# A change to a kernel

A Trainium2 kernel in raw Bass. Each change is traced through the code before it is run; then its result is given, and at the end why.

## The inputs

From the reference program:

~~~python
D_MODEL = 1024
BATCH = 1
SEQ = 512
DEPTH = 1
HG_HEADS = 8
HG_DK = 128
HG_DV = D_MODEL // HG_HEADS
HG_KWIDTH = HG_HEADS * HG_DK
HG_VWIDTH = HG_HEADS * HG_DV
HG_CHUNK = 64
AT_Q_HEADS = 16
AT_KV_HEADS = 4
AT_HEAD_DIM = D_MODEL // AT_Q_HEADS
AT_GROUP = AT_Q_HEADS // AT_KV_HEADS
WINDOW = 128
AT_BLOCK = WINDOW
AT_QWIDTH = AT_Q_HEADS * AT_HEAD_DIM
AT_KVWIDTH = AT_KV_HEADS * AT_HEAD_DIM
N_EXPERTS = 32
TOP_K = 4
D_FF_EXPERT = D_MODEL
SWIGLU_LIMIT = 7.0
SWIGLU_ALPHA = 1.702
MOE_BLOCK = 128
NORM_EPS = 1e-5
IN_SIZES = (HG_KWIDTH, HG_KWIDTH, HG_KWIDTH, HG_VWIDTH, HG_VWIDTH, AT_QWIDTH, AT_KVWIDTH, AT_KVWIDTH, D_MODEL, D_MODEL)
IN_WIDTH = sum(IN_SIZES)
IN_SPLITS = tuple(int(c) for c in np.cumsum(IN_SIZES)[:-1])
kernel_name = 'hybrid_hgrn2_swa_moe_encoder_block'
_drawn_inputs = setup_inputs
def setup_inputs(seed: int = 0) -> dict:
    key = jax.random.key(seed)
    ks = jax.random.split(key, 16)
    f32 = jnp.float32
    def nrm(k, shape, scale):
        return scale * jax.random.normal(k, shape, f32)
    x = jax.random.normal(ks[0], (BATCH, SEQ, D_MODEL), f32)
    norm_mix_gain = 1.0 + nrm(ks[1], (DEPTH, D_MODEL), 0.01)
    w_in = nrm(ks[2], (DEPTH, D_MODEL, IN_WIDTH), D_MODEL ** -0.5)
    hg_lb_fwd = nrm(ks[3], (DEPTH + 1, HG_KWIDTH), 0.1)
    hg_lb_bwd = nrm(ks[4], (DEPTH + 1, HG_KWIDTH), 0.1)
    hg_norm_gain = 1.0 + nrm(ks[5], (DEPTH, HG_DV), 0.01)
    attn_sink = nrm(ks[6], (DEPTH, AT_Q_HEADS), 0.5)
    w_out = nrm(ks[7], (DEPTH, D_MODEL, D_MODEL), D_MODEL ** -0.5)
    norm_ffn_gain = 1.0 + nrm(ks[8], (DEPTH, D_MODEL), 0.01)
    w_router = nrm(ks[9], (DEPTH, D_MODEL, N_EXPERTS), D_MODEL ** -0.5)
    b_router = nrm(ks[10], (DEPTH, N_EXPERTS), 0.01)
    w_up_gate = nrm(ks[11], (DEPTH, N_EXPERTS, D_MODEL, 2 * D_FF_EXPERT), D_MODEL ** -0.5)
    b_up_gate = nrm(ks[12], (DEPTH, N_EXPERTS, 2 * D_FF_EXPERT), 0.01)
    w_down = nrm(ks[13], (DEPTH, N_EXPERTS, D_FF_EXPERT, D_MODEL), D_FF_EXPERT ** -0.5)
    b_down = nrm(ks[14], (DEPTH, N_EXPERTS, D_MODEL), 0.01)
    final_norm_gain = 1.0 + nrm(ks[15], (D_MODEL,), 0.01)
    return {'x': x, 'norm_mix_gain': norm_mix_gain, 'w_in': w_in, 'hg_lb_fwd': hg_lb_fwd,
            'hg_lb_bwd': hg_lb_bwd, 'hg_norm_gain': hg_norm_gain, 'attn_sink': attn_sink,
            'w_out': w_out, 'norm_ffn_gain': norm_ffn_gain, 'w_router': w_router,
            'b_router': b_router, 'w_up_gate': w_up_gate, 'b_up_gate': b_up_gate,
            'w_down': w_down, 'b_down': b_down, 'final_norm_gain': final_norm_gain}
def setup_inputs(seed=0):
    import zlib
    import numpy as np
    out = dict(_drawn_inputs(seed))
    spreads = {}
    factors = {'hg_lb_fwd': 3.345,
     'hg_lb_bwd': 3.364,
     'hg_norm_gain': 2.938,
     'b_up_gate': 8.0,
     'b_down': 8.0,
     'final_norm_gain': 5.719}
    for name, (base, spread) in spreads.items():
        noise = np.random.default_rng([zlib.crc32(name.encode()), seed]).standard_normal(out[name].shape)
        drawn = base * np.exp(spread * noise) if base else spread * noise
        out[name] = __import__('jax').numpy.asarray(drawn.astype(out[name].dtype))
    for name, factor in factors.items():
        out[name] = (out[name] * factor).astype(out[name].dtype)
    return out
~~~

## The kernel

This version passes the check below. Parts that the changes do not touch are left out, as marked.

~~~python
from contextlib import ExitStack
import numpy as np
import concourse.bass as bass
from concourse import mybir
F32, F32R, BF16 = mybir.dt.float32, mybir.dt.float32r, mybir.dt.bfloat16
I32, U32 = mybir.dt.int32, mybir.dt.uint32
ALU, ACT, AX = mybir.AluOpType, mybir.ActivationFunctionType, mybir.AxisListType
P = 128
T, D = 512, 1024
NT, KD = T // P, D // P
NH = 8
CH = 64
NCH = T // CH
QH, KVH, DH = 16, 4, 64
WIN = 128
# ... lines 16 to 22 stand in the diff
NBC = 1 << NBC_BITS
MAXOVER = (T * TOPK - 1) // BLK
LATE = (NE - 2, NE - 1)
LIMIT, ALPHA = 7.0, 1.702
S_LIMIT = float(ALPHA * LIMIT / (1.0 + np.exp(-ALPHA * LIMIT)))
# ... lines 28 to 36 left out
K_ID, K_TF, K_TB, K_KF, K_KB, K_REL, K_SL, K_IO, K_LT, K_ON, K_CD, K_P1, K_EPS, K_SE, K_AS, K_TH, K_END = np.cumsum(
    [0, P, P, P, T, T, 3 * P, QH, NE * NBC, P, P, NE * (NB - 1), 1, 1, NE, NT * TOPK, NB - 1]).tolist()
R_LF, R_LB, R_NG, R_FG, R_END = 0, 16, 32, 40, 48
def constants():
    c = np.zeros((P, K_END + D), np.float32)
    i, s = np.arange(P), np.arange(P)[:, None]
    c[:, K_ID:K_TF] = np.eye(P)
    same = (i[None] // CH) == (s // CH)
    c[:, K_TF:K_TB] = same & (s <= i[None])
# ... lines 46 to 63 left out
def build(nc, x, norm_mix_gain, w_in, hg_lb_fwd, hg_lb_bwd, hg_norm_gain, attn_sink, w_out,
# ... lines 65 to 73 left out
    def sb(name, shape, dt=F32):
        size = int(np.prod(shape[1:])) * (2 if dt == BF16 else 4)
        t = nc.alloc_sbuf_tensor_at(name, shape, dt, offset=at[0])
        at[0] += -(-size // 32) * 32
        return t
    cst = sb("cst", [P, K_END])
# ... lines 80 to 130 left out
    assert at[0] <= 229368, at[0]
# ... lines 132 to 135 left out
    wraw = sb("wraw", [P, RAW, 2 * FF])
    wH = sb("wH", [P, SPLIT, 2 * FF], F32R)
    wL = sb("wL", [P, SPLIT, 2 * FF], F32R)
    assert at[0] == front_work
    mTL = sb("mTL", [P, KD, T], F32R)
# ... lines 141 to 147 stand in the diff
    ixg = sb("ixg", [P, 2], I32)
    ixs = sb("ixs", [P, 2], I32)
    ixq = sb("ixq", [P, 2], I32)
# ... lines 151 to 161 left out
    assert at[0] <= att_work
# ... lines 163 to 189 left out
    hot0 = sb("hot0", [P, NT, BLK])
    assert at[0] <= 229368, at[0]
    at[0] = front_work
    hot_col = sb("hot_col", [P, NT * TOPK, NE * NBC], F32R)
    at[0] = front_work
    hot_one = sb("hot_one", [P, NT * TOPK, NE], F32R)
    assert at[0] <= keep_work
    at[0] = att_work
    hot_slot = sb("hot_slot", [P, NT * TOPK, P], F32R)
    xTH = sb("xTH", [P, KD, BLK], F32R)
    xTL = sb("xTL", [P, KD, BLK], F32R)
    assert at[0] <= mid_top
    ovf = sb("ovf", [P, 4, NE * (NB - 1)])
    assert at[0] <= mid_top + KD * NE * 4
    at[0] = front_work
    ucl = sb("ucl", [P, FF]); sg = sb("sg", [P, FF]); actv = sb("actv", [P, FF])
    ysb_at = at[0]
    ysb = sb("ysb", [P, D])
    assert at[0] <= keep_work
    at[0] = ngain_at
    xg = sb("xg", [P, D])
    aTH = sb("aTH", [P, KD, BLK], F32R)
# ... lines 212 to 218 stand in the diff
    bd_at = at[0]
    bd = sb("bd", [P, D], F32R)
    assert at[0] <= att_work + NT * TOPK * P * 4
    at[0] = bd_at
    bdraw = sb("bdraw", [P, D])
    at[0] = att_work + NT * TOPK * P * 4 + 2 * KD * BLK * 4
    dg = sb("dg", [P, TOPK, P])
    assert at[0] <= mid_top
# ... lines 227 to 232 left out
    assert at[0] <= 229368, at[0]
# ... lines 234 to 236 left out
    assert at[0] <= att_work
    at[0] = front_work
    yk3a = sb("yk3a", [P, TOPK - 1, D])
    assert at[0] <= ysb_at
# ... lines 241 to 243 left out
    empty_all = sb("empty_all", [P, NE * NBC])
    tabf_all = sb("tabf_all", [P, NE * NBC])
# ... lines 246 to 250 left out
    nc_psum = nc.alloc_psum_tensor("psum", [P, 8 * 512], F32)
    bank = [nc_psum[:, i * 512:(i + 1) * 512] for i in range(8)]
    def sem(name):
        return nc.alloc_semaphore(name)
    def sems(name, n):
# ... lines 256 to 261 stand in the diff
        nc.tensor.matmul(ps, lh, rh, start=start, stop=False)
        nc.tensor.matmul(ps, lh, rl, start=False, stop=False)
        return nc.tensor.matmul(ps, ll, rh, start=False, stop=stop)
# ... lines 265 to 288 left out
    b_in, b_step = sem("b_in"), sem("b_step")
    top_ready, rT_done, rT_ready, wr_in, lg_done, r_step, rexp_ready = sem("top_ready"), sem("rT_done"), sem("rT_ready"), sem("wr_in"), sem("lg_done"), sem("r_step"), sem("rexp_ready")
    hot0_ready, pos_free = sem("hot0_ready"), sem("pos_free")
    tri_wr_ready, mask_ready, pos_done, place_ready = sem("tri_wr_ready"), sem("mask_ready"), sem("pos_done"), sem("place_ready")
# ... lines 293 to 296 left out
    ix_ready, xg_in, xg_zero = sem("ix_ready"), sem("xg_in"), sem("xg_zero")
    xT_done, xTh_ready, xTl_ready = sem("xT_done"), sem("xTh_ready"), sem("xTl_ready")
    ucl_ready, sg_ready, act_ready = sem("ucl_ready"), sem("sg_ready"), sem("act_ready")
    aT_done, aTh_ready, aTl_ready = sem("aT_done"), sem("aTh_ready"), sem("aTl_ready")
    y_ready, y_out = sem("y_ready"), sem("y_out")
    zeros_out, gate_out, ixq_ready, gs_in = sem("zeros_out"), sem("gate_out"), sem("ixq_ready"), sem("gs_in")
# ... lines 303 to 320 left out
    def first(i):
        return isinstance(i, int) and i == 0
    def wait_split(eng, k, b):
        eng.wait_ge(p_lo, BODY * k + (b + 1))
    def high(act, k, b):
# ... lines 326 to 328 left out
        nc.scalar.activation(wH[:, b % SPLIT, :], raw(b), ACT.Copy).then_inc(p_hi, 1)
# ... lines 330 to 356 left out
    hu = nc_psum[:, 0:4 * 512]
    ybank = nc_psum[:, 4 * 512:6 * 512]
    with nc.Block() as block:
        @block.sync
        def _(sp):
            sp.dma_start(cst[:, K_ID:K_TF], consts[:, K_ID:K_TF]).then_inc(id_in, 16)
# ... lines 363 to 366 left out
            for j in range(NT):
                sp.dma_start(xt[:, j, :], x[0, j * P:(j + 1) * P, :]).then_inc(x_in[j], 16)
                if j == 0:
                    sp.dma_start(cst[:, K_P1:], consts[:, K_P1:K_END]).then_inc(eps_in, 16)
            def load_block(slot, col, free):
                src = w_in_t[:, :, bass.ds(col, P)] if not isinstance(col, int) else w_in_t[:, :, col:col + P]
                if free is not None:
                    sp.wait_ge(fraw_in[slot], 16)
                    sp.wait_ge(w_lo, free)
                sp.dma_start(fraw[:, slot, :, :], src).then_inc(fraw_in[slot], 16)
# ... lines 377 to 380 left out
            sp.dma_start(cst[:, K_TF:K_P1], consts[:, K_TF:K_P1]).then_inc(cst_in, 16)
# ... lines 382 to 385 left out
            with sp.Fori(1, NH) as h:
                sp.dma_start(yd[bass.ds(h * (T * TOPK // NH), T * TOPK // NH), :].rearrange("(a p) d -> p a d", p=P),
                             consts[:, K_END:].unsqueeze(1).to_broadcast([P, T * TOPK // NH // P, D])).then_inc(zeros_out, 16)
                for b in range(8):
                    col = sp.snap(h * P + block_cols[b])
                    load_block(b % 4, col, sp.to_reg(8 * h + (PRE_B + b - 3)))
            d_src0 = w_out.rearrange("(q k p) n -> q p k n", p=P, k=2)
            def load_piece(k, b, src):
                if b >= RAW:
                    wait_split(sp, k, b - RAW)
                elif not first(k):
                    wait_split(sp, k - 1, b + BODY - RAW)
                sp.dma_start(raw(b) if len(src.shape) == 2 else raw(b).rearrange("p (k n) -> p k n", k=2), src).then_inc(wraw_in[b % RAW], 16)
            def up_src(e, p):
                return w_up_gate[0][bass.ds(e, 1), p * P:(p + 1) * P, :].rearrange("o p n -> (o p) n")
            def down_src(e, q):
                return w_down[0][bass.ds(e, 1), q * 2 * P:(q + 1) * 2 * P, :].rearrange("o (k p) n -> p (o k) n", p=P)
            sp.wait_ge(w_lo, PRE_B + 8 * NH)
            for q in range(2):
                load_piece(0, q, d_src0[q])
            sp.wait_ge(proj_done, PRE_G + 8 * NH)
            for q in range(2, 4):
# ... lines 408 to 414 stand in the diff
            sp.dma_start(wr[:, :, :], w_router[0].rearrange("(k p) n -> p k n", p=P)).then_inc(wr_in, 16)
# ... lines 416 to 421 stand in the diff
            def rows_out(j):
                sp.wait_ge(xr_ready, j + 1)
                sp.dma_start(x2d[j * P:(j + 1) * P, :], xr[:, j % 2, :]).then_inc(x2_out[j % 2], 16)
            sp.wait_ge(b_step, BIAS_STEPS)
            for p in (2, 3):
                load_piece(0, 4 + p, up_src(0, p))
            rows_out(0)
            rows_out(1)
            rows_out(2)
# ... lines 431 to 436 stand in the diff
                load_piece(0, 4 + p, up_src(0, p))
            load_piece(1, 0, up_src(1, 0))
            rows_out(3)
# ... lines 440 to 449 left out
            sp.wait_ge(y_out, 16 * LATE[0])
# ... lines 451 to 458 left out
            sp.wait_ge(p_used, used((NE - 1, 8), 4))
            sp.dma_start(yk3b[:, :], yd_t[NT - 1][:, TOPK - 1, :]).then_inc(yk_in[NT - 1], 16)
            load_rows(2, (NE, 3))
# ... lines 462 to 467 stand in the diff
                    load_piece(i + 1, q, down_src(e, q))
            run_overflow(sp, overflow, needs_code=True)
# ... lines 470 to 476 left out
        def _(pe):
            pe.wait_ge(id_in, 16)
            pe.wait_ge(vec_in, 64)
            nc.tensor.transpose(bank[0][:, 0:R_END], rows[:, :], cst[0:R_END, K_ID:K_ID + R_END]).then_inc(vecT_done, 1)
# ... lines 481 to 487 left out
            def project_cols(g, slot, by_tile, ready, bank_sem, bank_n):
# ... lines 489 to 524 left out
            def output(h):
# ... lines 526 to 530 left out
                for j in range(NT):
                    for qd, S, d in ((qdF, SF, 0), (qdB, SB, 1)):
                        for c in range(2):
                            n = 2 * j + c
                            tok, half = slice(n * CH, (n + 1) * CH), bank[6][c * CH:(c + 1) * CH, j * P:(j + 1) * P]
# ... lines 536 to 539 left out
            def scores(h, us):
# ... lines 541 to 543 left out
                for u in us:
# ... lines 545 to 550 left out
                    half = slice(a * DH, (a + 1) * DH)
                    nc.tensor.matmul(bank[4 + a][:, 0:len(tiles) * P], aqT[half, n * P:(n + 1) * P],
                                     kcur[half, tiles[0] * P:(tiles[-1] + 1) * P], start=True, stop=True).then_inc(s_done, 1)
# ... lines 554 to 679 left out
            def turn_rows(j):
                pe.wait_ge(h_ready, 2 * j + 2)
                for half in range(2):
                    if j:
                        pe.wait_ge(rT_ready, 2 * (j - 1) + half + 1)
# ... lines 685 to 687 left out
            def logits(j):
                pe.wait_ge(rT_ready, 2 * j + 2)
                pe.wait_ge(tri_wr_ready, 2)
# ... lines 691 to 697 left out
            def positions(j):
                pe.wait_ge(mask_ready, j + 1)
                pe.wait_ge(tri_wr_ready, 1)
# ... lines 701 to 774 left out
            def x_part(i):
                pe.wait_ge(xg_in, 16 * i)
                for b_ in range(2):
                    for k in range(4 * b_, 4 * b_ + 4):
                        last = nc.tensor.transpose(bank[6 + b_][:, (k % 4) * BLK:(k % 4 + 1) * BLK], xg[0:BLK, k * P:(k + 1) * P], ident[0:BLK, 0:BLK])
                    last.then_inc(xT_done, 1)
# ... lines 781 to 787 stand in the diff
                    pe.wait_ge(b_step, BIAS_STEPS)
# ... lines 789 to 795 stand in the diff
                for p in range(8):
                    if first(i):
                        pe.wait_ge(xTl_ready, p + 1)
                    wait_split(pe, k, b0 + p)
# ... lines 800 to 806 stand in the diff
                    if turn_last and p == 1:
                        a_part(i - 1, 2 * i + KD)
                    if isinstance(i, int) and i == NE - 1 and p == 4:
# ... lines 810 to 816 left out
            def a_part(i, x_before):
                pe.wait_ge(act_ready, i + 1)
                pe.wait_ge(xTl_ready, x_before)
                if not first(i):
                    pe.wait_ge(aTl_ready, 2 * i)
                if isinstance(i, int) and i == NE - 1:
                    pe.wait_ge(gt_step, 3)
                for b_ in range(2):
                    for k in range(4 * b_, 4 * b_ + 4):
                        last = nc.tensor.transpose(bank[6 + b_][:, (k % 4) * BLK:(k % 4 + 1) * BLK], actv[0:BLK, k * P:(k + 1) * P], ident[0:BLK, 0:BLK])
                    last.then_inc(aT_done, 1)
            def down_part(i, over=False, turn_next=False, high_=aTH, low_=aTL):
# ... lines 829 to 835 left out
                for q in range(4):
                    wait_split(pe, k, b0 + q)
                    slot = (b0 + q) % SPLIT
# ... lines 839 to 854 left out
            down_part(NE - 1, high_=xTH, low_=xTL)
            def combine(c, j, start, stop):
                for n in range(2):
                    cols = slice(n * 512, (n + 1) * 512)
                    ps, rows_of = bank[TILE_BANK[j] + n], place[0:BLK, c, j * P:(j + 1) * P]
                    nc.tensor.matmul(ps, rows_of, yH[c][0:BLK, cols], start=start, stop=False)
                    last = nc.tensor.matmul(ps, rows_of, yL[c][0:BLK, cols], start=False, stop=stop)
# ... lines 862 to 867 left out
            def last_tile(ks):
                for k in ks:
                    rows_of = yk3a[:, k, :] if k < TOPK - 1 else yk3b[:, :]
                    for n in range(2):
                        nc.tensor.matmul(bank[TILE_BANK[NT - 1] + n], dg[:, k, :], rows_of[:, n * 512:(n + 1) * 512],
# ... lines 873 to 879 stand in the diff
            down_bias(0)
            down_bias(1)
            pe.wait_ge(place_set, 8 + TOPK)
# ... lines 883 to 894 left out
            def overflow(i):
# ... lines 896 to 901 left out
                pe.wait_ge(place_set, 4 * (i - LATE[0]) + (4 + TOPK))
                pe.wait_ge(yL_ready, i - LATE[0] + 1)
# ... lines 904 to 907 left out
        def _(act):
# ... lines 909 to 916 left out
            for j in range(NT):
# ... lines 918 to 920 left out
                A(stat[:, 8 + j:9 + j], stat[:, j:j + 1], ACT.Sqrt, scale=1.0 / D, bias=eps).then_inc(sd0, 1)
            def split_ws(b, slot, raw_slot, raw_n, used):
# ... lines 923 to 925 left out
                A(wsH[:, slot, :, :], fraw[:, raw_slot, :, :], ACT.Copy).then_inc(w_hi, 1)
# ... lines 927 to 978 left out
            def norm_sqrt(h):
                act.wait_ge(oms_ready, h + 1)
                A(orow[:, 4:8], orow[:, 8:12], ACT.Sqrt, scale=1.0 / P, bias=eps).then_inc(osd_ready, 1)
# ... lines 982 to 1071 left out
            for k in range(4, KD):
                merged_high(k)
            def bias_high(n):
# ... lines 1075 to 1081 stand in the diff
            def row_squares(j):
                act.wait_ge(h_ready, 2 * j + 2)
                if j >= 2:
                    act.wait_ge(x2_out[j % 2], 16)
                A(xr[:, j % 2, :], hres[:, j, :], ACT.Square, accum_out=stat[:, 16 + j:17 + j]).then_inc(sd1, 1)
            def row_sqrt(j):
                act.wait_ge(sd1, 2 * j + 1)
                A(stat[:, 24 + j:25 + j], stat[:, 16 + j:17 + j], ACT.Sqrt, scale=1.0 / D, bias=eps).then_inc(sd1, 1)
            def rows_turned(j):
                for half in range(2):
                    act.wait_ge(rT_done, 2 * j + half + 1)
                    if j == 0 and half == 0:
                        act.wait_ge(wo_done, 3)
                    A(rT[:, 4 * half:4 * half + 4, j * P:(j + 1) * P],
                      bank[half].rearrange("p (k t) -> p k t", k=4), ACT.Copy).then_inc(rT_ready, 1)
# ... lines 1097 to 1110 left out
            def gate_exps():
                act.wait_ge(top_ready, NT + 1)
                for j in range(NT):
                    A(gst[:, j, 0:4], v8[:, j, 0:4], ACT.Exp, bias=gst[:, j, 4:5], accum_out=gst[:, j, 5:6]).then_inc(rexp_ready, 1)
# ... lines 1115 to 1121 left out
            def x_high(i, last_up):
                for b_ in range(2):
# ... lines 1124 to 1126 left out
                    A(xTH[:, 4 * b_:4 * b_ + 4, :], bank[6 + b_][:, 0:4 * BLK].rearrange("p (k s) -> p k s", k=4), ACT.Copy).then_inc(xTh_ready, 1)
# ... lines 1128 to 1134 left out
            def silu(i, over=False):
# ... lines 1136 to 1138 left out
                A(sg[0:BLK, :], hu[0:BLK, 0:FF], ACT.Silu, scale=ALPHA).then_inc(sg_ready, 1)
            def y_evac(i, over=False):
                act.wait_ge(p_used, used(down_at(i, over), 4))
                if not first(i):
                    act.wait_ge(y_out, 16 * i)
                A(ysb[0:BLK, :], ybank[0:BLK, :], ACT.Copy).then_inc(y_ready, 1)
            def y_gated(i, over=False):
                c = late(i)
                act.wait_ge(p_used, used(down_at(i, over), 4))
                act.wait_ge(gs_in, 16 * (i - LATE[0] + 1))
# ... lines 1149 to 1151 left out
                A(yH[c][0:BLK, :], pair(Y_BANK.get(i, 4) if isinstance(i, int) else 4)[0:BLK, :], ACT.Copy,
                  scale=gs[0:BLK, c:c + 1]).then_inc(yH_ready, 1)
# ... lines 1154 to 1206 left out
            def overflow(i):
# ... lines 1208 to 1215 left out
                act.wait_ge(x_ready, NT * (i - LATE[0]))
# ... lines 1217 to 1219 left out
            for j in range(NT):
# ... lines 1221 to 1223 left out
                A(stat[:, 40 + j:41 + j], stat[:, 32 + j:33 + j], ACT.Sqrt, scale=1.0 / D, bias=eps).then_inc(sd2, 1)
        @block.vector
        def _(dve):
# ... lines 1227 to 1242 left out
            V.tensor_tensor(lbs[:, 5, :], lbs[:, 2, :], lbs[:, 3, :], ALU.add).then_inc(lb_step, 1)
# ... lines 1244 to 1248 left out
            for t, (m, a) in ((fa, (-0.5, 0.5)), (fb_, (0.5, 0.5)), (fn, (0.25, -0.25)), (fk, (-0.25, 0.25))):
                V.tensor_scalar(t[:, :], lbs[:, 7, :], m, a, ALU.mult, ALU.add).then_inc(lb_step, 1)
# ... lines 1251 to 1278 left out
            def states(h, d):
# ... lines 1280 to 1292 left out
                for s in range(6):
                    n, b = (2 + s, 1 + s) if d == 0 else (5 - s, 6 - s)
                    dve.wait_ge(st_ready, n0 + (s + 2))
                    V.scalar_tensor_tensor(out=S[:, n, :], in0=S[:, b, :], scalar=dc[:, b:b + 1], in1=S[:, n, :],
                                           op0=ALU.mult, op1=ALU.add).then_inc(st_ready, 1)
            def softmax_front(h, us):
                for u in us:
# ... lines 1300 to 1307 left out
                    V.scalar_tensor_tensor(out=sbuf_s[:, a, 0:w], in0=cst[:, K_REL + c0:K_REL + c0 + w],
                                           scalar=cst[:, bass.ds(2 * h + (K_SL + a), 1)], in1=bank[4 + a][:, 0:w],
                                           op0=ALU.mult, op1=ALU.add).then_inc(s_ready, 1)
# ... lines 1311 to 1322 left out
            def gate(h, d):
# ... lines 1324 to 1328 left out
                V.tensor_scalar(f[:, :], th[:, :], fa[:, col], fb_[:, col], ALU.mult, ALU.add).then_inc(f_ready, 1)
                V.tensor_scalar(k[:, :], th[:, :], fn[:, col], fk[:, col], ALU.mult, ALU.add).then_inc(k_ready, 1)
            def cumulate(h, d):
# ... lines 1332 to 1336 left out
                V.tensor_tensor_scan(th[:, ::step], cst[:, K_KF:K_KB] if d == 0 else cst[:, K_KB:K_REL][:, ::-1],
                                     f[:, ::step], 0.0, ALU.mult, ALU.add).then_inc(cum_ready, 1)
# ... lines 1339 to 1342 left out
            def token_tile(h, j):
# ... lines 1344 to 1348 left out
                V.scalar_tensor_tensor(out=G1[:, j, :], in0=tht[:, j, 0, :], scalar=1.0, in1=bank[j % 2][:, P:2 * P],
                                       op0=ALU.add, op1=ALU.mult).then_inc(ts_free, 1)
                dve.wait_ge(ts_free, 4 * h + j + 1)
                V.scalar_tensor_tensor(out=G1[:, j, :], in0=tht[:, j, 1, :], scalar=1.0, in1=G1[:, j, :],
                                       op0=ALU.add, op1=ALU.mult).then_inc(G1_step, 1)
# ... lines 1354 to 1359 left out
            def norm_stats(h):
                dve.wait_ge(osq_ready, h + 1)
                V.tensor_reduce(orow[:, 8:12], ogt[:, :, :], AX.X, ALU.add).then_inc(oms_ready, 1)
            def gated_output(h):
# ... lines 1364 to 1373 left out
                V.tensor_tensor(m, m, ogt[:, :, :], ALU.add).then_inc(mg_ready, 1)
            def sink_sum(h, part):
                if part == 0:
                    dve.wait_ge(nm_ready, 8 * h + 8)
                    V.tensor_tensor(att[:, 24:32].rearrange("p (n a) -> p n a", a=2),
                                    att[:, 8:16].rearrange("p (n a) -> p n a", a=2),
                                    sinkb[:, bass.ds(2 * h, 2)].unsqueeze(1).to_broadcast([P, NT, 2]), ALU.add).then_inc(l_step, 1)
                else:
                    dve.wait_ge(se_ready, h + 1)
                    dve.wait_ge(p_ready, 8 * h + 8)
                    V.tensor_tensor(att[:, 40:48], att[:, 32:40], att[:, 16:24], ALU.add).then_inc(l_step, 1)
                    dve.wait_ge(l_step, 3 * h + 2)
                    V.reciprocal(att[:, 48:56], att[:, 40:48]).then_inc(l_step, 1)
            def gated_attention(h):
# ... lines 1388 to 1394 left out
                V.scalar_tensor_tensor(out=attn1[:, :, :], in0=tht[:, :, 2, :], scalar=1.0, in1=attn1[:, :, :],
                                       op0=ALU.add, op1=ALU.mult).then_inc(att_step, 1)
                dve.wait_ge(att_step, 2 * h + 2)
                V.tensor_copy(merged[:, :, bass.ds(h * P, P)], attn1[:, :, :]).then_inc(ma_ready, 1)
# ... lines 1399 to 1438 left out
            def low_piece(k, b):
                dve.wait_ge(p_hi, BODY * k + (b + 1))
                V.tensor_tensor(wL[:, b % SPLIT, :], raw(b), wH[:, b % SPLIT, :].bitcast(F32),
# ... lines 1442 to 1457 left out
            merged_low(4)
            low_piece(0, 2)
            merged_low(5)
# ... lines 1461 to 1471 stand in the diff
                ins.then_inc(r_step, 1)
                step[0] += 1
                dve.wait_ge(r_step, step[0])
            def add_rows(j):
# ... lines 1476 to 1480 left out
                for n in range(2):
                    hs = hres[:, j, n * 512:(n + 1) * 512]
                    V.tensor_tensor(hs, hs, bank[2 * j + n], ALU.add).then_inc(h_ready, 1)
# ... lines 1484 to 1492 left out
            def route(j):
# ... lines 1494 to 1504 left out
                with nc.allow_low_precision(reason="a sum of zeros and at most one one"):
                    V.tensor_reduce(msk[:, j, :], oh[:, j, :, :].rearrange("p k e -> p e k"), AX.X, ALU.add).then_inc(mask_ready, 1)
# ... lines 1507 to 1553 left out
            V.scalar_tensor_tensor(out=colf[:, :].rearrange("p (j k) -> p j k", j=NT), in0=idf[:, :, 0:TOPK], scalar=float(NBC),
                                   in1=blk_[:, :].rearrange("p (j k) -> p j k", j=NT), op0=ALU.mult,
                                   op1=ALU.add).then_inc(place_ready, 1)
# ... lines 1557 to 1593 left out
            def gates_and_overflow():
# ... lines 1595 to 1602 left out
                chain(V.tensor_tensor(ovf[:, 0, :].rearrange("p (e b) -> p e b", b=NB - 1),
                                      msum[:, :].unsqueeze(2).to_broadcast([P, NE, NB - 1]),
                                      cst[:, K_TH:K_END].unsqueeze(1).to_broadcast([P, NE, NB - 1]), ALU.is_gt))
                chain(V.memset(ovf[:, 1, :], 1.0))
                chain(V.tensor_tensor_scan(ovf[:, 2, :], ovf[:, 1, :], ovf[:, 0, :], 0.0, ALU.mult, ALU.add))
                chain(V.tensor_copy(ovc[:, 0:1], ovf[:, 2, NE * (NB - 1) - 1:]))
                chain(V.scalar_tensor_tensor(out=ovf[:, 3, :], in0=ovf[:, 2, :], scalar=cst[:, K_P1:K_P1 + 1], in1=ovf[:, 0, :],
                                             op0=ALU.is_equal, op1=ALU.mult))
                chain(V.tensor_tensor(ovf[:, 1, :], ovf[:, 3, :], cst[:, K_CD:K_CD + NE * (NB - 1)], ALU.mult))
                chain(V.tensor_reduce(ovc[:, 1:2], ovf[:, 1, :], AX.X, ALU.add))
                chain(V.tensor_copy(ovi[:, 0:1], ovc[:, 1:2]))
                V.tensor_copy(regs_in[:, 0:1], ovc[:, 0:1]).then_inc(over_ready, 1)
            def x_low(i):
                for b_ in range(2):
                    dve.wait_ge(xTh_ready, 2 * i + (KD - 2 + b_ + 1))
                    V.tensor_tensor(xTL[:, 4 * b_:4 * b_ + 4, :], bank[6 + b_][:, 0:4 * BLK].rearrange("p (k s) -> p k s", k=4),
                                    xTH[:, 4 * b_:4 * b_ + 4, :].bitcast(F32), ALU.subtract).then_inc(xTl_ready, 1)
            def a_low(i, high_=aTH, low_=aTL):
                for b_ in range(2):
                    dve.wait_ge(aTh_ready, 2 * i + b_ + 1)
                    V.scalar_tensor_tensor(out=low_[:, 4 * b_:4 * b_ + 4, :],
                                           in0=bank[6 + b_][:, 0:4 * BLK].rearrange("p (k s) -> p k s", k=4), scalar=1.0 / ALPHA,
                                           in1=high_[:, 4 * b_:4 * b_ + 4, :].bitcast(F32), op0=ALU.mult,
                                           op1=ALU.subtract).then_inc(aTl_ready, 1)
            def clip_up(i, over=False):
# ... lines 1628 to 1636 stand in the diff
                V.scalar_tensor_tensor(out=actv[0:BLK, :], in0=sg[0:BLK, :], scalar=S_LIMIT, in1=ucl[0:BLK, :], op0=ALU.min,
                                       op1=ALU.mult).then_inc(act_ready, 1)
            for b in (10, 11):
# ... lines 1640 to 1679 left out
            def y_low(i):
                c = late(i)
                dve.wait_ge(yH_ready, i - LATE[0] + 1)
# ... lines 1683 to 1685 left out
            def gather_sum(j):
                dve.wait_ge(yk_in[j], 16)
                for k in range(TOPK):
                    if k:
                        dve.wait_ge(sum_step, TOPK * j + k)
                    V.scalar_tensor_tensor(out=hres[:, j, :], in0=yk(j)[:, k, :], scalar=gates[:, j, k:k + 1], in1=hres[:, j, :],
                                           op0=ALU.mult, op1=ALU.add).then_inc(sum_step, 1)
            def add_late(j, n):
# ... lines 1694 to 1696 left out
                V.tensor_tensor(hres[:, j, :], hres[:, j, :], pair(TILE_BANK[j]), ALU.add).then_inc(x_ready, 1)
# ... lines 1698 to 1706 left out
            def overflow(i, code):
# ... lines 1708 to 1720 left out
                dve.wait_ge(place_set, 4 * (i - LATE[0]) + (1 + TOPK))
                V.tensor_scalar(tokf[:, 1:2], tokf[:, 0:1], -0.5 * T, None, ALU.add).then_inc(place_set, 1)
                dve.wait_ge(place_set, 4 * (i - LATE[0]) + (2 + TOPK))
                for n in range(2):
                    V.tensor_scalar(place[:, 0, n * NE * NBC:(n + 1) * NE * NBC], cst[:, K_IO:K_LT], tokf[:, n:n + 1],
                                    cst[:, K_ON:K_ON + 1], ALU.is_equal, ALU.mult).then_inc(place_set, 1)
# ... lines 1727 to 1740 left out
        def _(gp):
            G = nc.gpsimd
            G.memset(scF[:, :, :], 0.0).then_inc(zeroed, 1)
            G.memset(scB[:, :, :], 0.0).then_inc(zeroed, 1)
            gp.wait_ge(bc_in, 32)
            G.tensor_scalar(nsink[:, :], sinkb[:, :], -1.0, None, ALU.mult).then_inc(nsink_ready, 1)
# ... lines 1747 to 1752 left out
            def decayed(h, d):
# ... lines 1754 to 1758 left out
                G.tensor_tensor(qd[:, :], qp[:, :], qd[:, :], ALU.mult).then_inc(qk_ready, 1)
                G.tensor_tensor(ki[:, :], k[:, :], ki[:, :], ALU.mult).then_inc(qk_ready, 1)
            def kv_of(h):
# ... lines 1762 to 1764 left out
                src = kdup[:, kv, :] if isinstance(h, int) else kdup[:, bass.ds(kv, 1), :].rearrange("p o t -> p (o t)")
                G.tensor_copy(kcur[:, :], src).then_inc(kcur_ready, 1)
                if not first(h):
                    gp.wait_ge(att_done, 4 * h)
                G.tensor_copy(vcur[:, :, :], av[:, :, bass.ds(kv * DH, DH)]).then_inc(vcur_ready, 1)
            def head(h, is_first, is_last):
                decayed(h, 0)
                decayed(h, 1)
                for j in range(NT):
                    gp.wait_ge(G1_step, 4 * h + j + 1)
                    G.tensor_tensor(G1[:, j, :], G1[:, j, :], gainq[:, :], ALU.mult).then_inc(G1_ready, 1)
# ... lines 1776 to 1780 left out
                G.tensor_tensor(ss[:, :, :], scF[:, :, :], scB[:, :, :], ALU.add).then_inc(ss_ready, 1)
# ... lines 1782 to 1785 left out
            gp.wait_ge(mg_ready, NH)
            G.tensor_copy(tri[:, :, :], cst[:, K_LT:K_CD].rearrange("p (a s) -> p a s", a=2)).then_inc(tri_wr_ready, 1)
# ... lines 1788 to 1793 stand in the diff
            gp.wait_ge(xg_zero, 1)
            gp.wait_ge(tab_ready, 2)
            gp.wait_ge(x2_out[0], 32)
            gp.wait_ge(x2_out[1], 32)
            last_token, last_assignment = gp.to_reg(T - 1), gp.to_reg(TOPK * T - 1)
            def gather(i, code):
                gp.wait_ge(xT_done, 2 * i)
                src = tab[:, code, :] if isinstance(code, int) else tab[:, bass.ds(code, 1), :].rearrange("p o c -> p (o c)")
                G.tensor_copy(ixg[:, :], src).then_inc(ix_ready, 1)
                n = i if isinstance(i, int) else gp.to_reg(i)
                gp.wait_ge(x2_out[0], 32)
                gp.wait_ge(ix_ready, n)
                gp.indirect_dma_start(xg[0:BLK, :], None, x2d, bass.IndirectOffsetOnAxis(ap=ixg[0:BLK, 0:1], axis=0),
                                      bounds_check=last_token, oob_is_err=False).then_inc(xg_in, 16)
            def scatter(i, code):
                src = tab[:, code, :] if isinstance(code, int) else tab[:, bass.ds(code, 1), :].rearrange("p o c -> p (o c)")
                n, last = (i + 1, 16 * i) if isinstance(i, int) else (gp.to_reg(i + 1), gp.to_reg(16 * i))
                gp.wait_ge(tab_ready, 2)
                gp.wait_ge(y_ready, n)
                if not first(i):
                    gp.wait_ge(y_out, last)
                G.tensor_copy(ixs[:, :], src).then_inc(ixs_ready, 1)
                gp.wait_ge(tab_ready, 2)
# ... lines 1817 to 1829 stand in the diff
                dyn = not isinstance(i, int)
                src = tab[:, bass.ds(code, 1), :].rearrange("p o c -> p (o c)") if dyn else tab[:, code, :]
                landed, first_, combined = [gp.to_reg(v) if dyn else v for v in (16 * m, m + 1, NT * (m - 1))]
# ... lines 1833 to 1835 left out
                if dyn:
                    gp.wait_ge(gs_in, landed)
                    gp.wait_ge(comb_done, combined)
                G.tensor_copy(ixq[:, :], src).then_inc(ixq_ready, 1)
                gp.wait_ge(gate_out, 16)
                gp.wait_ge(ixq_ready, first_)
                gp.indirect_dma_start(gs[0:BLK, c:c + 1], None, gate_of, bass.IndirectOffsetOnAxis(ap=ixq[0:BLK, 1:2], axis=0),
                                      bounds_check=last_assignment, oob_is_err=False).then_inc(gs_in, 16)
                if dyn:
                    return
                G.tensor_scalar(tokf[:, 0:1], ixq[:, 0:1], 1.0, None, ALU.mult).then_inc(place_set, 1)
                gp.wait_ge(place_set, 4 * m + 1)
                G.tensor_scalar(tokf[:, 1:2], tokf[:, 0:1], -0.5 * T, None, ALU.add).then_inc(place_set, 1)
                gp.wait_ge(place_set, 4 * m + 2)
                for n in range(2):
                    G.tensor_scalar(place[:, c, n * NE * NBC:(n + 1) * NE * NBC], cst[:, K_IO:K_LT], tokf[:, n:n + 1],
                                    cst[:, K_ON:K_ON + 1], ALU.is_equal, ALU.mult).then_inc(place_set, 1)
                gp.wait_ge(place_set, 4 * m + 4)
                gp.wait_ge(gs_in, 16 * m + 16)
            for i in LATE:
                late_block(i, NBC * i)
            gp.wait_ge(over_ready, 1)
            for k in range(TOPK):
                G.tensor_scalar(dg[:, k, :], ident, gates[:, NT - 1, k:k + 1], cst[:, K_ON:K_ON + 1], ALU.mult,
                                ALU.mult).then_inc(place_set, 1)
            gp.wait_ge(y_out, 16 * LATE[0])
            def overflow(i, code):
# ... lines 1863 to 1868 stand in the diff
                G.memset(ixq[:, :], 0).then_inc(xg_zero, 1)
                gp.wait_ge(xg_zero, 3)
            run_overflow(gp, overflow, needs_code=True, ahead=all_blocks)
_INS = ['x', 'norm_mix_gain', 'w_in', 'hg_lb_fwd', 'hg_lb_bwd', 'hg_norm_gain', 'attn_sink', 'w_out',
        'norm_ffn_gain', 'w_router', 'b_router', 'w_up_gate', 'b_up_gate', 'w_down', 'b_down', 'final_norm_gain']
# ... lines 1874 to 1885 left out
~~~

## The check

Each version is built for the chip and then run in the instruction-level simulator with its race detector on. The run must end, and the outputs must be finite and agree with the reference within bounds. A version can fail by a data race, a semaphore race, a deadlock, NaN or inf, wrong values, a read of memory that it has not written, or a refusal by the build. The simulator fills memory that was never written with NaN and refuses most reads of bytes that still belong to an earlier tile. The race detector takes semaphore waits and drains, with what follows from them, as order. Queue order serves between TensorE's matmuls and transposes, except in the row-tile case below; on another engine it does not order a compute instruction's write after an earlier compute instruction's read, whatever the distance. It also counts as data races, when nothing orders them, two engines on one PSUM bank and 32-partition quadrant, reads included; two matmuls from different row tiles of one tiling mode into one bank and quadrant; and two Pool instructions in which different Q7 cores both read or both write the same 16 partitions, the cores being counted from each operand's start partition. A wait on an engine's compute instruction covers its earlier compute instructions. Most reads of SBUF or PSUM bytes last written under another tensor's name are refused, padding included.

## Change 1, to the kernel above

~~~diff
--- before.py
+++ after.py
@@ -16,7 +16,7 @@
 NE, TOPK, FF = 32, 4, 1024
 RAW, SPLIT = 6, 4
 BODY = 12
-BIAS_STEPS = 6
+BIAS_STEPS = 5
 BLK = 96
 NB = -(-T // BLK)
 NBC_BITS = (NB - 1).bit_length()
@@ -141,7 +141,8 @@
     assert at[0] <= keep_work
     at[0] = keep_work
     hres = sb("hres", [P, NT, D])
-    bias = sb("bias", [3 * NE, 2 * FF], BF16)
+    bias = sb("bias", [3 * NE, FF], BF16)
+    brow = sb("brow", [P, FF // 2])
     gd3 = sb("gd3", [P, NT, 3 * NE])
     tab = sb("tab", [P, NE * NBC, 2], I32)
     sel = sb("sel", [3 * NE, P], BF16)
@@ -212,7 +213,7 @@
     aTL = sb("aTL", [P, KD, BLK], F32R)
     assert at[0] <= att_work
     at[0] = small_top + 4 * 2 * FF * 4
-    braw = sb("braw", [3 * NE, 2 * FF])
+    braw = sb("braw", [3 * NE, FF])
     assert at[0] <= small_top + RAW * 2 * FF * 4
     at[0] = att_work
     place = sb("place", [P, 2, T], F32R)
@@ -256,6 +257,8 @@
         return [sem(f"{name}{i}") for i in range(n)]
     ident = cst[:, K_ID:K_TF]
     eps = cst[:, K_EPS:K_EPS + 1]
+    assert K_TF + FF <= K_SL
+    bias_u = cst[:, K_TF:K_TF + FF]
     gain_ffn = [vecs[:, R_FG + k:R_FG + k + 1] for k in range(KD)]
     gain_mix = [vecs[:, R_NG + k:R_NG + k + 1] for k in range(KD)]
     def mm3(ps, lh, ll, rh, rl, start, stop):
@@ -408,7 +411,7 @@
                 load_piece(0, q, d_src0[q])
             sp.wait_ge(p_lo, 2)
             for r in range(3):
-                sp.dma_start(braw[r * NE:(r + 1) * NE, :], b_up_gate[0]).then_inc(b_in, 16)
+                sp.dma_start(braw[r * NE:(r + 1) * NE, :], b_up_gate[0, :, 0:FF]).then_inc(b_in, 16)
             sp.wait_ge(mg_ready, NH)
             for j in range(NT):
                 sp.dma_start(hres[:, j, :], x[0, j * P:(j + 1) * P, :]).then_inc(h_in, 16)
@@ -416,6 +419,13 @@
             sp.dma_start(brb[:, :], b_router.to_broadcast([P, NE])).then_inc(wr_in, 16)
             sp.dma_start(ngain[:, :], norm_ffn_gain.to_broadcast([P, D])).then_inc(wr_in, 16)
             sp.dma_start(fgain[:, :], final_norm_gain.rearrange("(a n) -> a n", a=1).to_broadcast([P, D])).then_inc(wr_in, 16)
+            def load_bias_row(i, e):
+                if not first(i):
+                    sp.wait_ge(b_step, BIAS_STEPS + 2 * i)
+                for n in range(2):
+                    cols = slice(FF + n * FF // 2, FF + (n + 1) * FF // 2)
+                    sp.dma_start(brow[32 * n:32 * n + 1, :], b_up_gate[0][bass.ds(e, 1), cols]).then_inc(b_in, 16)
+            load_bias_row(0, 0)
             sp.wait_ge(mT_done, KD)
             for p in (0, 1, 4, 5):
                 load_piece(0, 4 + p, up_src(0, p))
@@ -431,6 +441,7 @@
             def load_body(e, begun=0):
                 for p in range(begun, 8):
                     load_piece(e, p, up_src(e, p))
+                load_bias_row(e, e)
                 for q in range(4):
                     load_piece(e, 8 + q, down_src(e - 1, q))
             for p in range(6, 8):
@@ -462,6 +473,7 @@
             def overflow(i, code):
                 e = nc.s_assert_within(code >> NBC_BITS, 0, NE - 1, skip_runtime_bounds_check_because="codes are below NE * NBC")
                 sp.wait_ge(x_ready, NT)
+                load_bias_row(i, e)
                 for p in range(8):
                     load_piece(i, 4 + p, up_src(e, p))
                 for q in range(4):
@@ -781,7 +793,7 @@
             def up_part(i, over=False, turn_last=False):
                 k, b0 = up_at(i, over)
                 if not first(i):
-                    pe.wait_ge(ucl_ready, i)
+                    pe.wait_ge(ucl_ready, 2 * i - 1)
                     pe.wait_ge(sg_ready, i)
                 pe.wait_ge(sel_ready, i + 1)
                 if first(i):
@@ -789,7 +801,7 @@
                     pe.wait_ge(rT_ready, 2 * NT)
                     pe.wait_ge(top_ready, NT)
                     pe.wait_ge(pos_free, 1)
-                for n in range(4):
+                for n in range(2):
                     nc.tensor.matmul(bank[n][0:BLK, :], sel[:, 0:BLK], bias[:, n * 512:(n + 1) * 512], start=True, stop=False)
                 if not first(i):
                     pe.wait_ge(xTl_ready, 2 * i + KD)
@@ -800,7 +812,7 @@
                     slot = (b0 + p) % SPLIT
                     for n in range(4):
                         cols = slice(n * 512, (n + 1) * 512)
-                        last = mm3(bank[n][0:BLK, :], xTH[:, p, :], xTL[:, p, :], wH[:, slot, cols], wL[:, slot, cols], False, p == 7)
+                        last = mm3(bank[n][0:BLK, :], xTH[:, p, :], xTL[:, p, :], wH[:, slot, cols], wL[:, slot, cols], n >= 2 and p == 0, p == 7)
                     last.then_inc(p_used, 1)
                     if first(i) and p == 2:
                         table()
@@ -873,7 +885,7 @@
                                          start=k == 0, stop=False)
             pe.wait_ge(place_set, 8)
             pe.wait_ge(yL_ready, 1)
-            pe.wait_ge(ucl_ready, NE)
+            pe.wait_ge(ucl_ready, 2 * NE - 1)
             combine(0, 0, True, False)
             combine(0, 1, True, False)
             pe.wait_ge(bd_step, 4)
@@ -1075,7 +1087,8 @@
                 left = (3 - n) * NE
                 if n == 0:
                     act.wait_ge(b_in, 16 * 3)
-                act.wait_ge(b_step, 2 * n + 1)
+                else:
+                    act.wait_ge(b_step, 2 * n)
                 A(bias[0:left, :], braw[0:left, :], ACT.Copy).then_inc(b_step, 1)
             for n in range(3):
                 bias_high(n)
@@ -1461,11 +1474,9 @@
             merged_low(6)
             low_piece(0, 3)
             merged_low(7)
-            dve.wait_ge(b_in, 16 * 3)
-            V.tensor_scalar(braw[:, FF:2 * FF], braw[:, FF:2 * FF], 1.0, None, ALU.add).then_inc(b_step, 1)
             for n in range(2):
                 left = (2 - n) * NE
-                dve.wait_ge(b_step, 2 * n + 2)
+                dve.wait_ge(b_step, 2 * n + 1)
                 V.tensor_tensor(braw[0:left, :], braw[0:left, :], bias[0:left, :], ALU.subtract).then_inc(b_step, 1)
             step = [0]
             def chain(ins):
@@ -1628,9 +1639,13 @@
                 dve.wait_ge(p_used, used(up_at(i, over), 8))
                 if not first(i):
                     dve.wait_ge(act_ready, i)
-                V.tensor_scalar(ucl[0:BLK, :], hu[0:BLK, FF:2 * FF], 1.0 + LIMIT, 1.0 - LIMIT, ALU.min, ALU.max).then_inc(ucl_ready, 1)
+                dve.wait_ge(b_step, BIAS_STEPS + 2 * i + 2)
+                V.scalar_tensor_tensor(out=ucl[0:BLK, :], in0=hu[0:BLK, FF:2 * FF], scalar=1.0, in1=bias_u[0:BLK, :], op0=ALU.add,
+                                       op1=ALU.add).then_inc(ucl_ready, 1)
+                dve.wait_ge(ucl_ready, 2 * i + 1)
+                V.tensor_scalar(ucl[0:BLK, :], ucl[0:BLK, :], 1.0 + LIMIT, 1.0 - LIMIT, ALU.min, ALU.max).then_inc(ucl_ready, 1)
             def swiglu(i):
-                dve.wait_ge(ucl_ready, i + 1)
+                dve.wait_ge(ucl_ready, 2 * i + 2)
                 dve.wait_ge(sg_ready, i + 1)
                 if not first(i):
                     dve.wait_ge(aT_done, 2 * i)
@@ -1788,6 +1803,16 @@
             gp.wait_ge(wr_in, 64)
             G.tensor_tensor(wr[:, :, :], wr[:, :, :], vecs[:, R_FG:R_FG + KD].unsqueeze(2).to_broadcast([P, KD, NE]),
                             ALU.mult).then_inc(tri_wr_ready, 1)
+            def spread_bias(i):
+                rows_in, added = (16 * 3 + 32 * (i + 1), 2 * i - 1) if isinstance(i, int) else (gp.to_reg(32 * i + (16 * 3 + 32)), gp.to_reg(2 * i - 1))
+                gp.wait_ge(b_step, BIAS_STEPS)
+                gp.wait_ge(b_in, rows_in)
+                if not first(i):
+                    gp.wait_ge(ucl_ready, added)
+                for n in range(2):
+                    G.partition_broadcast(bias_u[0:BLK, n * (FF // 2):(n + 1) * (FF // 2)], brow[32 * n:32 * n + 1, :],
+                                          BLK).then_inc(b_step, 1)
+            spread_bias(0)
             gp.wait_ge(xr_ready, NT)
             G.memset(xg[:, :], 0.0).then_inc(xg_zero, 1)
             G.memset(gs[:, :], 0.0).then_inc(xg_zero, 1)
@@ -1817,13 +1842,18 @@
                 gp.wait_ge(ixs_ready, i + 1)
                 gp.indirect_dma_start(yd, bass.IndirectOffsetOnAxis(ap=ixs[0:BLK, 1:2], axis=0), ysb[0:BLK, :], None,
                                       bounds_check=last_assignment, oob_is_err=False).then_inc(y_out, 16)
-            for i in range(1, 4):
-                gather(i, NBC * i)
+            gather(1, NBC)
+            gather(2, NBC * 2)
+            spread_bias(1)
+            gather(3, NBC * 3)
+            spread_bias(2)
             gp.wait_ge(zeros_out, 16 * NH)
             scatter(0, 0)
             with gp.Fori(2, NE - 2) as i:
                 gather(i + 2, NBC * (i + 2))
+                spread_bias(i + 1)
                 scatter(i - 1, NBC * (i - 1))
+            spread_bias(NE - 1)
             scatter(LATE[0] - 1, NBC * (LATE[0] - 1))
             def late_block(i, code):
                 c, m = late(i), i - LATE[0]
@@ -1863,6 +1893,7 @@
                 code = gp.snap(code)
                 gp.wait_ge(comb_done, NT * (i - (NE - 1)))
                 gather(i, code)
+                spread_bias(i)
                 late_block(i, code)
             def all_blocks():
                 gp.wait_ge(tab_ready, 4)
~~~

### Trace

1. The hunks in order.
 - `BIAS_STEPS` goes from 6 to 5.
 - `bias` halves to [96, FF] BF16, and `brow` [P, 512] F32 is new.
 - `braw` halves to [96, FF].
 - `bias_u` is a view of `cst[:, K_TF:K_TF + FF]`.
 - SP: the three `braw` DMAs take columns 0:FF. `load_bias_row` adds two row DMAs on `b_in`, called for block 0, in `load_body` and in `overflow`.
 - PE: the `ucl_ready` waits become 2i-1 and 2NE-1. The bias matmul covers banks 0 and 1 only, and banks 2 and 3 start at p == 0.
 - ACT: `bias_high` waits are renumbered.
 - DVE: the plus-one step goes, the residual waits are renumbered, and `clip_up` becomes two instructions with two `ucl_ready` increments.
 - Pool: `spread_bias` adds two `partition_broadcast` per block, each incrementing `b_step`.

2. Space. `bias` was 2048 x 2 = 4096 B per partition. It is now 1024 x 2 = 2048 B, and `brow` adds 512 x 4 = 2048 B. The sum is unchanged, so every later offset in that run stays. `braw` only shrinks.

3. The `cst` view. Offsets are K_TF 128, K_TB 256, K_KF 384, K_KB 896, K_REL 1408 and K_SL 1792. `bias_u` covers 128 to 1151, so the assert holds (1152 <= 1792). It takes the triangles, K_KF and half of K_KB. The printed readers of K_KF and K_KB are the DVE scans, which precede `mg_ready` = NH. Pool waits for that value before `tri` is made, hence before `spread_bias(0)`. `ident` at 0 to 127 and the K_LT range lie outside. Readers of the triangles are in lines left out.

4. Does the renumbered residual chain close? ACT n=0 waits `b_in` 48 and gives `b_step` 1. DVE n=0 waits 1 and gives 2. ACT n=1 waits 2 and gives 3. DVE n=1 waits 3 and gives 4. ACT n=2 waits 4 and gives 5. That equals `BIAS_STEPS`, and `sel` times the three stacked terms still gives the gate bias.

5. PSUM starts. In `up_part`, n = 0 and 1 open with the `sel` matmul and continue with start False. For n = 2 and 3, `n >= 2 and p == 0` sets start on the first of the three products; `mm3` passes False to the next two. No stale accumulation remains. Before these writes PE has waited `ucl_ready` 2i-1, the first `clip_up` instruction of block i-1, which is the only one reading `hu[0:BLK, FF:2 * FF]`. For i=1 that is 1, for i=31 it is 61. The second instruction reads and writes only `ucl`.

6. `clip_up` operands: in0 is PSUM, in1 is SBUF, both from partition 0, so only one tensor input comes from PSUM. The value is (u + 1) + b, clamped to [1-7, 1+7], the same quantity as before. The in-place second instruction waits `ucl_ready` 2i+1, and `swiglu` waits 2i+2. Values agree.

7. The steady state of `brow` and `bias_u`. `spread_bias(0)` waits `b_in` 48 + 32 = 80 and raises `b_step` to 7. `load_bias_row(1, 1)` waits 5 + 2 = 7, so row 0 has been read before it is overwritten. `spread_bias(1)` waits `b_in` 112 and `ucl_ready` 1, so `bias_u` has been read. Block 15: SP waits 35, Pool waits `b_in` 560 and `ucl_ready` 29, DVE waits 37. Block 31: SP waits 67, Pool waits 1072 and 61, DVE waits 69. From block 1 onward, each pair of row DMAs is issued only after Pool has consumed the previous total, so no later increment can stand in for an earlier one.

8. Could the new waits lock? In the Pool loop, trip i runs gather(i+2), `spread_bias(i+1)`, scatter(i-1). The spread needs row i+1, which SP issues after the eight up pieces of block i+1. Those pieces need down pieces of block i-1 consumed, and `y_evac(i-1)` needs scatter(i-2), from the previous trip. `y_evac(i)` needs scatter(i-1) but comes after down(i), later than those up pieces. No cycle shows in the printed lines; the ACT body is left out.

9. `partition_broadcast` reads one partition of `brow` at 0 or 32 and writes 96 partitions from 0; both calls write disjoint columns. It touches SBUF only, which is legal for GpSimd.

10. The remaining place is the start of `b_in`. The three `braw` DMAs raise it to 48, and ACT waits with `act.wait_ge(b_in, 16 * 3)` at n == 0. The new `load_bias_row(0, 0)` adds 32 more on the same semaphore. Is it held back until ACT has passed that wait? For i = 0 `first(i)` is true, so its own `b_step` wait is skipped. Between the `braw` DMAs and the call, SP has `sp.wait_ge(mg_ready, NH)` and then DMAs to `hres`, `wr`, `brb`, `ngain` and `fgain`, with no wait on `b_in` or `b_step`. `mg_ready` comes from DVE's `gated_output`; it neither follows the landing of `braw` nor ACT's `bias_high`, which ACT runs after all of `merged_high`.

11. Do queue rules order the five DMAs? The Trainium skill's DMA page states that completion is not FIFO per issuing engine, and that two DMAs in flight sharing one semaphore can fill each other's count. A one-partition `brow` load runs on its own choice of engines, and HWDGE posts the unused part of its 16 at once. So the threshold 48 can be met by, for example, two `braw` completions and one `brow` completion, while the third 32-row copy of `braw` is still landing. ACT would then read it too early. The old code issued exactly three DMAs on `b_in` for the whole kernel, so 48 was a full total; now the possible total before the wait is 80.

12. Forecast. The first fault is at ACT's `b_in` wait of 48: different sets of increments can meet it, and no printed line on SP separates the two groups. This is structural on every schedule, though the data itself may well arrive in time. The detector should report it as a semaphore race ahead of any data race on `braw` that follows from it. Values, space and the steady-state handshakes look sound.

Verdict before the run: it fails with a semaphore race (chance of passing: 10 in 100).

### Result

The version failed with a semaphore race.

~~~text
SemaphoreRace: Activation (I-3999) waits for semaphore $193 b_in >= 48, which can be met by SP (I-321) (incremented it to 16), SP (I-322) (incremented it to 32), SP (I-323) (incremented it to 48) and also by SP (I-323) (incremented it to 48), SP (I-333) (incremented it to 64), SP (I-334) (incremented it to 80): on hardware the wait may pass after either.
~~~

## Trying a fix

Step 10 found it: I-3999 is ACT's `b_in` wait for 48, I-321 to I-323 are the `braw` copies, and I-333 and I-334 are the row copies of `load_bias_row(0, 0)`. The call must follow `bias_high(0)`; SP's existing `b_step` wait provides that order.

~~~diff
--- before.py
+++ after.py
@@ -426,5 +426,4 @@
                     cols = slice(FF + n * FF // 2, FF + (n + 1) * FF // 2)
                     sp.dma_start(brow[32 * n:32 * n + 1, :], b_up_gate[0][bass.ds(e, 1), cols]).then_inc(b_in, 16)
-            load_bias_row(0, 0)
             sp.wait_ge(mT_done, KD)
             for p in (0, 1, 4, 5):
@@ -434,4 +433,5 @@
                 sp.dma_start(x2d[j * P:(j + 1) * P, :], xr[:, j % 2, :]).then_inc(x2_out[j % 2], 16)
             sp.wait_ge(b_step, BIAS_STEPS)
+            load_bias_row(0, 0)
             for p in (2, 3):
                 load_piece(0, 4 + p, up_src(0, p))
~~~

`b_step` 5 follows ACT's wait on `b_in`, so both row increments come after it. No wait, count or byte changes, and `rows_out` still follows the row loads, so Pool's wait for 80 closes no cycle. A data race may have been hidden: the second `partition_broadcast` reads from partition 32, where Q7 cores count from that operand's start, while neighbouring Pool instructions read all partitions from 0. That keeps the odds moderate. Chance of passing: 58 in 100.

The patched version failed with a data race.

~~~text
RaceCondition: Serialization hazard (Pool instruction with Q7 core 2 reading SBUF partitions 32-47 then Pool instruction with Q7 core 0 reading SBUF partitions 32-47): the earlier instruction is Pool instruction #102 and engine Pool is only synchronized with Pool instructions through #100 when the current instruction issues; two Q7 cores both reading, or both writing, the same 16 SBUF partitions at the same time can corrupt data and hang the Pool engine (seen on trn2 hardware). Make the Pool engine wait for the earlier instruction's completion before it issues the current one.
Earlier instruction:
I-6154 :  PL TensorTensor wait:S[wr_in]>=64 out=[dt.float32@wr_131_set:[[256, 128], [1, 256]]] in=[dt.float32@wr_131_set:[[256, 128], [1, 256]], dt.float32@vecs_50_set+40:[[48, 128], [1, 8], [0, 32]]] op=AluOpType.mult  update:S[tri_wr_ready]++1
Current instruction:
[cut]
~~~

### A second try, on top of the first

The `b_in` message is gone, so the first patch closed that race and a fault it hid now shows. I-6154, the `wr` multiply, reads all partitions from 0, so Q7 core 2 reads 32 to 47. The current instruction is cut. It is likely the second `partition_broadcast` of `spread_bias(0)`: `brow[32 * n:32 * n + 1, :]` with n = 1 starts at partition 32, and core 0 reads that group. Pool is synchronized through #100 and the multiply is #102; no wait on `tri_wr_ready` stands between. Later blocks also mix this operand with Pool work counted from 0. Both rows must start at partition 0. `brow` holds 512 columns there; `cst` columns 1152 to 1663 lie in K_KB and K_REL, whose printed readers are DVE's, finished before `b_step` 5. One placement cures every call, where waits would be needed around each.

~~~diff
--- before.py
+++ after.py
@@ -258,6 +258,7 @@
     ident = cst[:, K_ID:K_TF]
     eps = cst[:, K_EPS:K_EPS + 1]
-    assert K_TF + FF <= K_SL
+    assert K_TF + FF + FF // 2 <= K_SL
     bias_u = cst[:, K_TF:K_TF + FF]
+    bias_rows = (brow[0:1, :], cst[0:1, K_TF + FF:K_TF + FF + FF // 2])
     gain_ffn = [vecs[:, R_FG + k:R_FG + k + 1] for k in range(KD)]
     gain_mix = [vecs[:, R_NG + k:R_NG + k + 1] for k in range(KD)]
@@ -425,5 +426,5 @@
                 for n in range(2):
                     cols = slice(FF + n * FF // 2, FF + (n + 1) * FF // 2)
-                    sp.dma_start(brow[32 * n:32 * n + 1, :], b_up_gate[0][bass.ds(e, 1), cols]).then_inc(b_in, 16)
+                    sp.dma_start(bias_rows[n], b_up_gate[0][bass.ds(e, 1), cols]).then_inc(b_in, 16)
             sp.wait_ge(mT_done, KD)
             for p in (0, 1, 4, 5):
@@ -1811,5 +1812,5 @@
                     gp.wait_ge(ucl_ready, added)
                 for n in range(2):
-                    G.partition_broadcast(bias_u[0:BLK, n * (FF // 2):(n + 1) * (FF // 2)], brow[32 * n:32 * n + 1, :],
+                    G.partition_broadcast(bias_u[0:BLK, n * (FF // 2):(n + 1) * (FF // 2)], bias_rows[n],
                                           BLK).then_inc(b_step, 1)
             spread_bias(0)
~~~

Each broadcast now reads partition 0 through core 0, as do Pool operands that start at 0, so no group has two reading cores. The new row ends at column 1664, below K_SL at 1792 and clear of `bias_u`, with no allocation added. Loads follow `b_step` 5, after the DVE scans and scores; later loads wait for both broadcasts. The risk is an unprinted late reader of K_KB or K_REL, or another hidden fault in left-out code. Chance of passing: 76 in 100.

The patched version passed the check.

The pass confirms both repairs in the check; the patched version was not run on a chip. Moving the call cures the semaphore race, and the shared start partition cures the Q7 hazard. The two row loads of block 0 give up their early issue. Two uses of "must" are too strong: a separate semaphore for the row loads, or an SP wait for `b_in` 48 before them, would also cure the first race, and Pool waits around the second broadcast the other. Readers of K_KB or K_REL in left-out lines were guessed at.

## Why change 1 failed

The Trainium skill's DMA page gives the first rule: completion is not FIFO per issuing engine, and in-flight DMAs sharing one semaphore can fill each other's count. Before the change, `b_in` had only the three `braw` copies, so 48 was a full total.

The second rule is in the check: two Pool instructions in which different Q7 cores both read the same 16 partitions count as a data race when nothing orders them; the skill's GPSIMD page adds that consecutive Pool instructions are no barrier between Q7 cores. The check counts cores from each operand's start partition, so a row that starts at partition 32 is read by core 0, while core 2 reads that group for an operand that starts at 0. The kernel before the change had no `brow` operand at 32. The message's current instruction is cut, so that it is the second broadcast is inferred; the patch that moves only that row to partition 0, and passes, bears this out.

A chip could be harmed by either fault: ACT could copy `braw` rows that have not landed, giving wrong biases, and two cores reading one group at the same time can corrupt data or hang Pool. The earlier issue of the `braw` loads may make the first rare; neither was run on a chip.

The trace in hindsight. Steps 10 and 11 decided the first fault, and both hold. Step 9 tested the columns and the memory of the two broadcasts, but not which Q7 core reads partition 32 beside neighbouring Pool instructions; that was the second fault, hidden until the first was mended. Step 12 called the steady-state handshakes sound, which was too wide: no printed wait orders the second broadcast of `spread_bias(i + 1)` before the `ixs` copy of `scatter(i - 1)`, which reads all partitions from 0. Step 3 left the triangle readers to unprinted lines, and step 8 left the ACT body open. The patched version ran to the end with no race there, which speaks for its own order; it does not settle whether the failing order could lock.

To carry over. When a change adds DMAs to a semaphore that already has a fixed-count wait, check that the new increments are ordered after that wait, or after the increments that it counts; the first trip, where a guard skips the handshake, needs its own check. For a new Pool instruction, also check each operand's start partition against its unwaited Pool neighbours.
